# A change to a kernel

A Trainium2 kernel in Tile. Each change is traced through the code before it is run; then its result is given, and at the end why.

## The inputs

From the reference program:

~~~python
D_MODEL = 1024
BATCH = 1
SEQ = 2048
DEPTH = 1
D_MIX = 2 * D_MODEL
D_ATT = D_MIX // 2
ATT_HEAD_DIM = 64
ATT_HEADS = D_ATT // ATT_HEAD_DIM
ATT_STEPS = 128
DILATIONS = (1, 4, 16)
D_SSM = D_MIX - D_ATT
SSM_HEAD_DIM = 64
SSM_HEADS = D_SSM // SSM_HEAD_DIM
SSM_GROUPS = 2
SSM_STATE = 128
CONV_WIDTH = 4
CHUNK = 128
D_CONV = D_SSM + 2 * SSM_GROUPS * SSM_STATE
D_IN_PROJ = 4 * D_ATT + D_SSM + D_CONV + SSM_HEADS
SPLITS = (D_ATT, 2 * D_ATT, 3 * D_ATT, 4 * D_ATT, 4 * D_ATT + D_SSM, 4 * D_ATT + D_SSM + D_CONV)
NORM_EPS = 1e-5
kernel_name = 'hybrid_dilated_attn_ssd_block'
_drawn_inputs = setup_inputs
def setup_inputs(seed: int = 0) -> dict:
    key = jax.random.key(seed)
    ks = jax.random.split(key, 14)
    beta = (8.0 * DEPTH) ** -0.25
    f32 = jnp.float32
    x = jax.random.normal(ks[0], (BATCH, SEQ, D_MODEL), f32)
    col_scale = np.ones((D_IN_PROJ,), np.float32)
    col_scale[2 * D_ATT:3 * D_ATT] = beta
    col_scale[4 * D_ATT + D_SSM:4 * D_ATT + 2 * D_SSM] = beta
    w_in = jax.random.normal(ks[1], (DEPTH, D_MODEL, D_IN_PROJ), f32) * (D_MODEL ** -0.5) * jnp.asarray(col_scale)
    conv_w = jax.random.normal(ks[2], (DEPTH, CONV_WIDTH, D_CONV), f32) * (CONV_WIDTH ** -0.5)
    conv_b = 0.02 * jax.random.normal(ks[3], (DEPTH, D_CONV), f32)
    dt0 = jnp.exp(jax.random.uniform(ks[4], (DEPTH, SSM_HEADS), f32, math.log(1e-3), math.log(1e-1)))
    dt_bias = dt0 + jnp.log(-jnp.expm1(-dt0))
    a_log = jnp.log(jax.random.uniform(ks[5], (DEPTH, SSM_HEADS), f32, 1.0, 16.0))
    d_skip = 1.0 + 0.1 * jax.random.normal(ks[6], (DEPTH, SSM_HEADS), f32)
    att_norm_g = 1.0 + 0.1 * jax.random.normal(ks[7], (DEPTH, D_ATT), f32)
    ssm_norm_g = 1.0 + 0.1 * jax.random.normal(ks[8], (DEPTH, D_SSM), f32)
    w_out = jax.random.normal(ks[9], (DEPTH, D_MIX, D_MODEL), f32) * (D_MIX ** -0.5) * beta
    ln_g = 1.0 + 0.1 * jax.random.normal(ks[10], (DEPTH, D_MODEL), f32)
    ln_b = 0.02 * jax.random.normal(ks[11], (DEPTH, D_MODEL), f32)
    return {'x': x, 'w_in': w_in, 'conv_w': conv_w, 'conv_b': conv_b, 'dt_bias': dt_bias,
            'a_log': a_log, 'd_skip': d_skip, 'att_norm_g': att_norm_g, 'ssm_norm_g': ssm_norm_g,
            'w_out': w_out, 'ln_g': ln_g, 'ln_b': ln_b}
def setup_inputs(seed=0):
    import zlib
    import numpy as np
    out = dict(_drawn_inputs(seed))
    spreads = {}
    factors = {'conv_b': 3.806, 'ln_b': 2.849, 'd_skip': 2.683}
    for name, (base, spread) in spreads.items():
        noise = np.random.default_rng([zlib.crc32(name.encode()), seed]).standard_normal(out[name].shape)
        drawn = base * np.exp(spread * noise) if base else spread * noise
        out[name] = __import__('jax').numpy.asarray(drawn.astype(out[name].dtype))
    for name, factor in factors.items():
        out[name] = (out[name] * factor).astype(out[name].dtype)
    return out
~~~

## The kernel

This version passes the check below. Parts that the changes do not touch are left out, as marked.

~~~python
from contextlib import ExitStack
import numpy as np
import concourse.bass as bass
import concourse.tile as tile
from concourse import mybir
from concourse._compat import with_exitstack
F32 = mybir.dt.float32
F32R = mybir.dt.float32r
AF = mybir.ActivationFunctionType
OP = mybir.AluOpType
PSUM = bass.MemoryType.PSUM
DRAM = bass.MemoryType.DRAM
S = 2048
D = 1024
NR = 16
NJ = 128
BIG = 1.0e30
EPS = 1e-5
RR = [4 * (r % 4) + r // 4 for r in range(NR)]
OPTS = dict(schedule_with_timeline_sim=True)
ALPHA = float(np.float32(2.0 ** 0.25))
@with_exitstack
def hybrid_layer(ctx, tc, xT, xc, w52, wv, convw, convb, dtb, alog, dskp, gcol, wout,
                 lng, lnb, tabs, cst, out):
    nc = tc.nc
    def dap(t, off, ap):
        return bass.AP(tensor=t.tensor, offset=t.offset + off, ap=ap)
    ORDER = [*range(8, 16), *range(8)]
    consts = ctx.enter_context(tc.tile_pool(name="consts", bufs=1))
    dram = ctx.enter_context(tc.tile_pool(name="scr", bufs=1, space=DRAM))
    def dtile(name, shape):
        return dram.tile(shape, F32, name=name, tag=name)
# ... lines 33 to 36 left out
    d_wc = dtile("d_wc", [12, 7, 128, 1024])
    d_dt = dtile("d_dt", [128, 16, 16])
    d_xs = [dtile(f"d_xs{g}", [16, 128, 4, 128]) for g in range(2)]
    d_zs = [dtile(f"d_zs{g}", [16, 128, 2, 4, 64]) for g in range(2)]
# ... lines 41 to 50 left out
    ident = consts.tile([128, 128], F32, name="ident")
    one = consts.tile([128, 1], F32, name="one")
    nc.gpsimd.memset(one, 1.0)
    epst = consts.tile([128, 1], F32, name="epst")
    nc.gpsimd.memset(epst, EPS)
    gc = consts.tile([128, 16], F32, name="gc")
    def evac(i, o, a):
        if i % 2:
            nc.vector.tensor_copy(o, a)
        else:
            nc.scalar.copy(o, a)
    LEFT = ("B11", "T1", "B21", "T2", "B22", "T4", "T3")
    with ExitStack() as c1:
        sm = c1.enter_context(tc.tile_pool(name="sm", bufs=1))
        pp = c1.enter_context(tc.tile_pool(name="pp", bufs=5, space=PSUM))
        ss = c1.enter_context(tc.tile_pool(name="ss", bufs=3, space=PSUM))
        tri = sm.tile([128, 128], F32, name="tri")
        cw = sm.tile([128, 12, 4], F32, name="cw")
        cb = sm.tile([128, 12], F32, name="cb")
        dsk = sm.tile([128, 8], F32, name="dsk")
        tp = c1.enter_context(tc.tile_pool(name="tp", bufs=1, reuse_waits="tile"))
        def operand(nm):
            return [tp.tile([128, 4, 512], F32R, name=f"T{nm}{x}") for x in "hl"]
        def keep_T(nm, a):
            nc.sync.dma_start(d_T[0, nm][a].rearrange("p k t -> p (k t)"),
                              T0[nm][a].bitcast(F32).rearrange("p k t -> p (k t)"))
        vstage = ExitStack()
        ts = vstage.enter_context(tc.tile_pool(name="ts", bufs=1, reuse_waits="tile"))
        vp = vstage.enter_context(tc.tile_pool(name="vp", bufs=1, side="right", reuse_waits="tile"))
        T0 = {nm: operand(nm) for nm in ("B11", "B21", "B22")}
        B12 = [vp.tile([128, 4, 512], F32R, name=f"B12{x}") for x in "hl"]
        second = [operand(f"T{c}") for c in range(1, 5)]
        def x_op(k, i, a):
            if i:
                return second[k // 2][a][:, 2 * (k % 2):2 * (k % 2) + 2]
            left, right = (T0["B11"], B12) if k < 4 else (T0["B21"], T0["B22"])
            return left[a][:, k % 4], right[a][:, k % 4]
        COLS = ((0, 352), (352, 344), (696, 344))
        vw, vr, rows = {}, {}, {}
        def ask_v(pc, k):
            c0, w = COLS[pc]
            vr[k] = vp.tile([128, 352], F32, name="vraw", bufs=5)[:, 0:w]
            nc.gpsimd.dma_start(vr[k], wv[:, k, c0:c0 + w])
        def conv_v(pc, k):
            w, raw = COLS[pc][1], vr[k]
            vw[k] = vh, vl = [vp.tile([128, 352], F32R, name=f"v{p}{k}")[:, 0:w] for p in "hl"]
            nc.scalar.copy(vh, raw)
            nc.gpsimd.tensor_tensor(vl, raw, vh.bitcast(F32), op=OP.subtract)
        def ask_rows(key, src, cuts=1):
            rows[key] = st = ts.tile([128, 1024], F32, name="st", bufs=5)
            w = 1024 // cuts
            for c in range(cuts):
                nc.gpsimd.dma_start(st[:, w * c:w * c + w], src[:, w * c:w * c + w])
        def ask_x(k, i, cuts=1):
            ask_rows(("x", k, i), xT[k * 128:(k + 1) * 128, i * 1024:(i + 1) * 1024], cuts)
        def conv_x(k, i, cuts=1):
            st = rows["x", k, i].rearrange("p (a t) -> p a t", a=2)
            h, l = x_op(k, i, 0), x_op(k, i, 1)
            for c in range(2 if i == 0 or cuts == 2 else 1):
                s = slice(c, c + 1) if cuts == 2 else slice(0, 2)
                hc, lc, r = (h[c], l[c], st[:, c]) if i == 0 else (h[:, s], l[:, s], st[:, s])
                nc.scalar.copy(hc, r)
                nc.vector.tensor_tensor(lc, r, hc.bitcast(F32), op=OP.subtract)
        def v_mm(ps, pc, i, r, k):
            t = slice(r % 4 * NJ, r % 4 * NJ + NJ)
            if i:
                h, l = [x_op(k, i, a)[:, r // 4, t] for a in range(2)]
            else:
                h, l = [x_op(k, i, a)[r // 4][:, t] for a in range(2)]
            ps = ps[:, 0:COLS[pc][1]]
            nc.tensor.matmul(ps, h, vw[k][0], start=(k == 0), stop=False)
            nc.tensor.matmul(ps, h, vw[k][1], start=False, stop=False)
            nc.tensor.matmul(ps, l, vw[k][0], start=False, stop=(k == 7))
        dtj = vp.tile([128, 256], F32, name="dtj")
        def v_out(ps, pc, r):
            c0, w = COLS[pc]
            if pc == 2:
                w -= 16
                nc.vector.tensor_copy(dtj[:, 16 * r:16 * r + 16], ps[:, w:w + 16])
            vt = vp.tile([128, 352], F32, name="vt", bufs=6)[:, 0:w]
            evac(r, vt, ps[:, 0:w])
            nc.sync.dma_start(dap(d_v[0], 4 * r * D + c0, [[64 * D, 32], [D, 4], [1, w]]), vt)
        def keep_second(nm, j, a):
            t = second[j + (0 if nm == "B11" else 2)][a].rearrange("p (k f) t -> p k f t", f=2)
            nc.sync.dma_start(d_T[1, nm][a][:, 2 * j:2 * j + 2], t[:, :, int(nm == "B22")].bitcast(F32))
        def ask_sums(k):
            for h in range(2):
                kk = k + 4 * h
                ask_rows(("s", k, h), xT[kk * 128:(kk + 1) * 128, 0:1024])
        def sums_first(k, c):
            if k == 0 and c == 0:
                for n in range(1, 5):
                    T0[f"T{n}"] = operand(f"T{n}")
            r = [rows["s", k, h] for h in range(2)]
            b11, b12, b21, b22 = r[0][:, 0:512], r[0][:, 512:1024], r[1][:, 0:512], r[1][:, 512:1024]
            nm, o, a, b = (("T1", b11, b12, b11), ("T3", b12, b22, b12), ("T2", b22, b22, b11),
                           ("T4", b21, b22, b21))[c]
            h, l = [t[:, k] for t in T0[nm]]
            nc.vector.tensor_tensor(o, a, b, op=OP.subtract)
            nc.scalar.copy(h, o)
            nc.vector.tensor_tensor(l, o, h.bitcast(F32), op=OP.subtract)
        def sums_load(pool, p, k):
            r = [pool.tile([128, 1024], F32, name="st", bufs=2) for _ in range(2)]
            for h in range(2):
                kk = k + 4 * h
                nc.sync.dma_start(r[h], xT[kk * 128:(kk + 1) * 128, p * 1024:(p + 1) * 1024])
            return r
        def sums_part(pool, p, k, r, c):
            b11, b12, b21, b22 = r[0][:, 0:512], r[0][:, 512:1024], r[1][:, 0:512], r[1][:, 512:1024]
            nm, o, a, b = (("T1", b11, b12, b11), ("T3", b12, b22, b12), ("T2", b22, b22, b11),
                           ("T4", b21, b22, b21))[c]
            nc.vector.tensor_tensor(o, a, b, op=OP.subtract)
            t = pool.tile([128, 2, 512], F32R, name="to", bufs=2)
            nc.scalar.copy(t[:, 0], o)
            nc.vector.tensor_tensor(t[:, 1], o, t[:, 0].bitcast(F32), op=OP.subtract)
            nc.sync.dma_start(dap(d_T[p, nm], k * 512, [[2048, 128], [128 * 2048, 2], [1, 512]]), t.bitcast(F32))
        def split_w(e, hf, raw, t, store=True):
            g = gc[:, e:e + 1]
            nc.scalar.activation(t[:, 0], raw, AF.Copy, scale=g)
            nc.vector.scalar_tensor_tensor(t[:, 1], raw, g, t[:, 0].bitcast(F32), op0=OP.mult, op1=OP.subtract)
            put_w = lambda queue: queue.dma_start(d_wo[e][:, :, hf * 512:hf * 512 + 512], t.bitcast(F32))
            if store:
                put_w(nc.sync)
            else:
                after(2, lambda: put_w(nc.gpsimd))
        def split_row(e, hf):
            split_w(e, hf, rows["w", e][:, 512 * hf:512 * hf + 512],
                    ts.tile([128, 2, 512], F32R, name="to", bufs=3))
        plan = {}
        def at_step(n, f):
            plan.setdefault(n, []).append(f)
        order = [(i, pc, k) for i in (1, 0) for pc in range(3) for k in range(8)]
        for n, (i, pc, k) in enumerate(order):
            if n > 3:
                at_step(n - 4, lambda pc=pc, k=k: ask_v(pc, k))
                if n < 8:
                    at_step(n - 4, lambda k=k: ask_x(k, 1))
            if n > 1:
                at_step(n - 2, lambda pc=pc, k=k: conv_v(pc, k))
                if n < 8:
                    at_step(n - 2, lambda k=k: conv_x(k, 1))
        for k in range(8):
            at_step(8 + 2 * k, lambda k=k: ask_x(k, 0))
            at_step(10 + 2 * k, lambda k=k: conv_x(k, 0))
        for e in range(8):
            n = 9 + 4 * e
# ... lines 197 to 207 left out
        def first_loads():
            nc.sync.dma_start(ident, cst[:, 0:128])
            nc.sync.dma_start(tri, cst[:, 128:256])
            nc.sync.dma_start(cw, convw)
            nc.sync.dma_start(cb, convb)
            nc.sync.dma_start(dsk, dskp)
            nc.sync.dma_start(gc, gcol)
        at_step(2, first_loads)
        E = mybir.EngineType
        QUEUES = {E.PE, E.DVE, E.Activation, E.Pool}
        with tc.manual_schedule(engines=QUEUES):
            for k in range(4):
                ask_v(0, k)
                ask_x(k, 1, 2 if k == 0 else 1)
            for k in range(2):
                conv_v(0, k)
                conv_x(k, 1, 2 if k == 0 else 1)
            for n, (i, pc, k) in enumerate(order):
                if k == 0:
                    pst = [pp.tile([128, 512], F32, name="pp") for _ in range(5)]
                    pst += [ss.tile([128, 512], F32, name="ss") for _ in range(3)]
                for f in plan.pop(n, ()):
                    f()
                for r in range(8):
                    v_mm(pst[r], pc, i, r, k)
                if k == 7:
                    for r in range(8):
                        v_out(pst[r], pc, 8 * i + r)
            nc.sync.dma_start(d_dt.rearrange("j r h -> j (r h)"), dtj)
        vstage.close()
        wp = c1.enter_context(tc.tile_pool(name="wp", bufs=7, reuse_waits="tile"))
        wr = c1.enter_context(tc.tile_pool(name="wr", bufs=7, reuse_waits="tile"))
        ev = c1.enter_context(tc.tile_pool(name="ev", bufs=6, reuse_waits="tile"))
        def token_side(p):
            T = []
            def step(nm):
                def f():
                    T.append([tp.tile([128, 4, 512], F32R, name=f"T{nm}{x}") for x in "hl"])
                    for a, t in enumerate(T[-1]):
                        nc.gpsimd.dma_start(t.rearrange("p k t -> p (k t)"),
                                            d_T[p, nm][a].rearrange("p k t -> p (k t)"))
                return f
            return T, [step(nm) for nm in LEFT]
        def column_load(ct0, ct1, queue=nc.gpsimd, part=False):
            q = {}
            def load(nm, ct, h):
                q[nm] = wr.tile([128, 4, 128], F32, name="wr")
                queue.dma_start(q[nm], w52[ct][:, 4 * h:4 * h + 4, :])
            def first():
                q["S1"] = wr.tile([128, 4, 128], F32, name="wr")
                load("A11", ct0, 0)
            if part:
                return q, [lambda: load("A11", ct0, 0), lambda: load("A12", ct0, 1), lambda: load("A22", ct1, 1)]
            return q, [first, lambda: load("A12", ct0, 1), lambda: load("A22", ct1, 1), lambda: load("A21", ct1, 0)]
        SUMS = (1, 3, 4, 6)
        def column_side(q, save=None):
            W = []
            tt = lambda o, a, b, op=OP.subtract: nc.vector.tensor_tensor(q[o], q[a], q[b], op=op)
            def slot():
                W.append(wp.tile([128, 2, 4, 128], F32R, name="w"))
            def two(i, nm):
                t = W[i]
                nc.scalar.copy(t[:, 0], q[nm])
                nc.gpsimd.tensor_tensor(t[:, 1], q[nm], t[:, 0].bitcast(F32), op=OP.subtract)
                if save is not None and i in SUMS:
                    nc.sync.dma_start(d_wc[save, i], t.bitcast(F32).rearrange("p a k c -> p (a k c)"))
            def sums():
                tt("S1", "A21", "A22", OP.add)
                tt("A21", "A11", "A21")
            steps = [[], [slot, lambda: two(0, "A11")], [sums, slot, slot, lambda: two(2, "A12")],
                     [lambda: two(1, "S1")], [lambda: tt("A11", "S1", "A11")],
                     [lambda: tt("A12", "A12", "A11"), slot, lambda: two(3, "A11")],
                     [slot, lambda: two(4, "A12")], [slot, lambda: two(5, "A22")], [slot, lambda: two(6, "A21")]]
            return W, [lambda fs=fs: [f() for f in fs] for fs in steps]
        def column_reload(u, q):
            W = []
            def step(i):
                t = wp.tile([128, 2, 4, 128], F32R, name="w")
                if i in SUMS:
                    nc.gpsimd.dma_start(t.rearrange("p a k c -> p (a k c)"), d_wc[u, i])
                else:
                    nm = {0: "A11", 2: "A12", 5: "A22"}[i]
                    nc.scalar.copy(t[:, 0], q[nm])
                    nc.gpsimd.tensor_tensor(t[:, 1], q[nm], t[:, 0].bitcast(F32), op=OP.subtract)
                W.append(t)
            return W, [lambda: None] + [lambda i=i: step(i) for i in range(7)]
        later, count = {}, [0]
        def after(n, f):
            later.setdefault(count[0] + n, []).append(f)
        def flush():
            while later.get(count[0]):
                later[count[0]].pop(0)()
            count[0] += 1
        def products(W, T, fin, to=None):
            def mm(ps, i, start=True):
                w, (th, tl) = W[i], T[i]
                for k in range(4):
                    nc.tensor.matmul(ps, w[:, 0, k], th[:, k], start=start and k == 0, stop=False,
                                     skip_group_check=not start)
                    nc.tensor.matmul(ps, w[:, 0, k], tl[:, k], start=False, stop=False,
                                     skip_group_check=not start)
                    nc.tensor.matmul(ps, w[:, 1, k], th[:, k], start=False, stop=(k == 3),
                                     skip_group_check=not start)
            def keep(ps):
                e = ev.tile([128, 512], F32, name="ev")
                nc.scalar.copy(e, ps)
                return e
            def put(ci, q, a, e, op=OP.add):
                if to:
                    v = lambda x: x.rearrange("p (s j) -> p s j", j=NJ)
                    nc.vector.tensor_tensor(to(ci, q), v(a), v(e), op=op)
                else:
                    nc.vector.tensor_tensor(e, a, e, op=op)
                after(1, lambda: fin(ci, q, e))
            pa, pd, pc, pb = [pp.tile([128, 512], F32, name="pp") for _ in range(4)]
# ... lines 323 to 344 left out
        def fin_z(p, i):
            def f(ci, q, e):
                nc.scalar.activation(e, e, AF.Silu)
                s = 512 * (2 * p + q)
                nc.sync.dma_start(d_za[i + ci][:, s:s + 512], e)
            return f
        def fin_qk(p, i, to):
            def f(ci, q, e):
                s = 512 * (2 * p + q)
                nc.sync.dma_start(to[i + ci][:, s:s + 512], e)
            return f
        def fin_zs(p, i):
            t = cp.tile([128, 16, 2, 8, 8], F32, name="ez", bufs=1)
            def f(ci, q, e):
                nc.scalar.activation(t[:, :, ci, 4 * q:4 * q + 4].rearrange("p n r j -> p r n j"),
                                     e.rearrange("p (r n j) -> p r n j", r=4, j=8), AF.Silu)
                if (ci, q) == (1, 0):
                    nc.sync.dma_start(dap(d_zs[i // 4], 256 * p + i % 4 * 64,
                                          [[512, 128], [128 * 512, 16], [1, 128]]),
                                      t.rearrange("p n c r j -> p n (c r j)"))
            return f
        def fin_u(i):
            def f(ci, q, e):
                nc.sync.dma_start(d_cu[i + ci][:, q], e)
            return f
        def conv_tile(i, U):
            u = cp.tile([128, 19, NJ], F32, name="U", bufs=2)
            for tb in range(2):
                nc.gpsimd.dma_start(u[:, 3 + tb:19:4, :], d_cu[i][:, tb].rearrange("p (s j) -> p s j", j=NJ))
            nc.gpsimd.dma_start(u[:, 0, 1:NJ], d_cu[i][:, 1, 3 * NJ:4 * NJ - 1])
            nc.gpsimd.memset(u[:, 0:3, 0:1], 0.0)
            U.append(u)
        def conv_fin(i, U):
            def f(ci, q, e):
                nc.vector.tensor_copy(U[ci][:, 1 + q, 1:NJ], U[ci][:, 17 + q, 0:NJ - 1])
                if (ci, q) in ((1, 0), (0, 1)):
                    for n, g in enumerate(conv_steps(U[ci], i + ci)):
                        after((0, 1, 2, 3, 5)[n] + 4 * ci, g)
            return f
        def conv_steps(U, i):
            acc = []
            def first():
                acc.append(cp.tile([128, NR, NJ], F32, name="acc", bufs=1))
                nc.scalar.activation(acc[0], U[:, 0:16, :], AF.Copy, scale=cw[:, i, 0:1])
            def tap(j):
                return lambda: nc.vector.scalar_tensor_tensor(acc[0], U[:, j:j + 16, :], cw[:, i, j:j + 1], acc[0],
                                                              op0=OP.mult, op1=OP.add)
# ... lines 392 to 405 left out
        dts = sm.tile([128, 16, 16], F32, name="dts")
        cs = sm.tile([128, 16, 16], F32, name="cs")
        een = sm.tile([128, 16, 16], F32, name="een")
        dec = sm.tile([128, 16, 16], F32, name="dec")
        def decays(dp):
            ones = dp.tile([128, 128], F32, name="ones")
            nc.gpsimd.memset(ones, 1.0)
            dtbt = dp.tile([128, 16], F32, name="dtbt")
            nc.sync.dma_start(dtbt, dtb)
            al = dp.tile([128, 16], F32, name="al")
            nc.sync.dma_start(al, alog)
            bb = lambda a: a[:, None, :].to_broadcast([128, 16, 16])
            v3 = lambda a: a.rearrange("p (n h) -> p n h", h=16)
            xr = dp.tile([128, 16, 16], F32, name="xr")
            for r in range(NR):
                nc.sync.dma_start(xr[8 * r:8 * r + 8], dap(d_dt, r * 16, [[256, 8], [2048, 16], [1, 16]]))
            yield
            nc.vector.tensor_tensor(xr, xr, bb(dtbt), op=OP.add)
            u = dp.tile([128, 16, 16], F32, name="u")
            nc.scalar.activation(u, xr, AF.Abs)
            nc.scalar.activation(u, u, AF.Exp, scale=-1.0)
            z = dp.tile([128, 16, 16], F32, name="z")
            nc.vector.tensor_scalar(z, u, 2.0, None, op0=OP.add)
            nc.vector.reciprocal(z, z)
            nc.vector.tensor_tensor(z, z, u, op=OP.mult)
            z2 = dp.tile([128, 16, 16], F32, name="z2")
            nc.vector.tensor_tensor(z2, z, z, op=OP.mult)
            h = dp.tile([128, 16, 16], F32, name="h")
            nc.vector.tensor_scalar(h, z2, 2.0 / 17, 2.0 / 15, op0=OP.mult, op1=OP.add)
            for m in (13, 11, 9, 7, 5, 3, 1):
                nc.vector.tensor_tensor(h, h, z2, op=OP.mult)
                nc.vector.tensor_scalar(h, h, 2.0 / m, None, op0=OP.add)
            nc.vector.tensor_tensor(h, h, z, op=OP.mult)
            nc.vector.tensor_scalar(xr, xr, 0.0, None, op0=OP.max)
            nc.vector.tensor_tensor(dts, xr, h, op=OP.add)
            nc.scalar.activation(al, al, AF.Exp)
            nc.vector.tensor_scalar(al, al, -1.0, None, op0=OP.mult)
            adt = dp.tile([128, 16, 16], F32, name="adt")
            nc.vector.tensor_tensor(adt, dts, bb(al), op=OP.mult)
            yield
            pc = ss.tile([128, 512], F32, name="ss")
            a2 = adt.rearrange("p n h -> p (n h)")
            nc.tensor.matmul(pc[:, 0:256], tri, a2, start=True, stop=True)
            nc.tensor.matmul(pc[:, 256:512], ones, a2, start=True, stop=True)
            nc.vector.tensor_copy(cs, v3(pc[:, 0:256]))
            nc.vector.tensor_tensor(een, v3(pc[:, 256:512]), cs, op=OP.subtract)
            nc.scalar.activation(een, een, AF.Exp)
            nc.scalar.activation(dec, v3(pc[:, 256:512]), AF.Exp)
            yield
            pt2 = ss.tile([128, 512], F32, name="ss")
            for i in range(2):
                nc.tensor.transpose(pt2[:, i * 128:(i + 1) * 128],
                                    cs.rearrange("p n h -> p (n h)")[:, i * 128:(i + 1) * 128], ident)
            cst2 = dp.tile([128, 2, 128], F32, name="cst2")
            nc.vector.tensor_copy(cst2, pt2[:, 0:256].rearrange("p (i l) -> p i l", l=128))
            nc.sync.dma_start(dap(d_cs, 0, [[128, 128], [128 * 128, 2], [1, 128]]), cst2)
        def copy_v(b):
            nc.gpsimd.dma_start(d_v[1][b], dap(d_v[0], (b % 4 * 512 + b // 4 * 16) * D, [[64 * D, 8], [1, 16 * D]]))
# ... lines 464 to 466 left out
        def ssd_load(n, g):
            A = dict(n=n, g=g)
            A["csb"] = csb = sd.tile([128, 8, 128], F32, name="csb", bufs=1)
            A["xs"] = xs = sd.tile([128, 4, 128], F32, name="xs", bufs=2)
            nc.scalar.dma_start(xs, d_xs[g][n])
            A["bc"] = bc = sd.tile([128, 2, 128], F32, name="bc", bufs=2)
            nc.scalar.dma_start(bc, d_bc[g][:, n])
            nc.scalar.dma_start(csb, dap(d_cs, (n * 16 + g * 8) * 128, [[0, 128], [128, 8], [1, 128]]))
            return A
        def ssd1(A):
            n, g, xs, bc, csb = [A[k] for k in ("n", "g", "xs", "bc", "csb")]
            px = ss.tile([128, 512], F32, name="ss")
            for c in range(4):
                nc.tensor.transpose(px[:, c * 128:(c + 1) * 128], xs[:, c, :], ident)
            A["xdt"] = xdt = sd.tile([128, 512], F32, name="xdt")
            nc.vector.tensor_tensor(h64(xdt), h64(px), b64(dts, n, g), op=OP.mult)
            A["pb"] = pb = ss.tile([128, 512], F32, name="ss")
            nc.tensor.transpose(pb[:, 0:128], bc[:, 0, :], ident)
            nc.tensor.matmul(pb[:, 128:256], bc[:, 0, :], bc[:, 1, :], start=True, stop=True)
            if n < 15:
                A["bs"] = bs = [sd.tile([128, 128], F32R, name=f"bs{p}", bufs=2) for p in "hl"]
                nc.scalar.copy(bs[0], pb[:, 0:128])
                A["xde"] = xde = sd.tile([128, 512], F32, name="xde")
                nc.gpsimd.tensor_tensor(h64(xde), h64(xdt), b64(een, n, g), op=OP.mult)
            A["mt"] = mt = sd.tile([128, 8, 128], F32, name="mt")
            for h in range(8):
                nc.scalar.activation(mt[:, h, :], csb[:, h, :], AF.Relu, scale=-1.0,
                                     bias=cs[:, n, 8 * g + h:8 * g + h + 1])
        def ssd2(A):
            n, g, csb, mt, pb = [A[k] for k in ("n", "g", "csb", "mt", "pb")]
# ... lines 497 to 501 left out
            if n < 15:
                A["xds"] = xds = [sd.tile([128, 512], F32R, name=f"xde{p}") for p in "hl"]
                nc.scalar.copy(xds[0], A["xde"])
                nc.gpsimd.tensor_tensor(xds[1], A["xde"], xds[0].bitcast(F32), op=OP.subtract)
            if n:
                A["e2"] = e2 = sd.tile([128, 4, 128], F32, name="e2")
# ... lines 508 to 510 left out
        def ssd3(A):
            g = A["g"]
            A["xd"] = xd = sd.tile([128, 4, 128], F32, name="xd")
            A["zt"] = zt = sd.tile([128, 2, 4, 64], F32, name="zt", bufs=1)
            nc.scalar.dma_start(zt, d_zs[g][A["n"]])
        def ssd4(A):
            n, g, xdt, mt, xd = [A[k] for k in ("n", "g", "xdt", "mt", "xd")]
            if n:
                po = ss.tile([128, 512], F32, name="ss")
# ... lines 520 to 522 left out
                y = sd.tile([128, 4, 128], F32, name="y")
                nc.vector.tensor_tensor(y, v4(po), A["e2"], op=OP.mult)
                if n < 15:
                    nc.gpsimd.tensor_tensor(h64(H[g]), h64(H[g]), b64(dec, n, g), op=OP.mult)
            pd = ss.tile([128, 512], F32, name="ss")
            for h in range(8):
# ... lines 529 to 536 left out
        def ssd5(A):
            n, g, xd, zt = [A[k] for k in ("n", "g", "xd", "zt")]
            if n < 15:
                bs, xds = A["bs"], A["xds"]
                pst = ss.tile([128, 512], F32, name="ss")
                for i, (a, b) in enumerate(((0, 0), (0, 1), (1, 0))):
                    nc.tensor.matmul(pst, bs[a], xds[b], start=(i == 0), stop=(i == 2))
                if n:
                    nc.vector.tensor_tensor(H[g], H[g], pst, op=OP.add)
                else:
                    nc.vector.tensor_copy(H[g], pst)
            yz = xd.rearrange("p c (h l) -> p c h l", h=2)
            nc.vector.tensor_tensor(yz, yz, zt.rearrange("p h c l -> p c h l"), op=OP.mult)
# ... lines 550 to 558 left out
        base = {"c": 40, "s": 32, "q": 0, "k": 8, "z": 24}
        cts = [(base[k] + i, base[k] + i + 1) for _, (k, i) in jobs]
        T = [T0[nm] for nm in LEFT]
        q, steps_ = column_load(*cts[0])
        for f in steps_:
            f()
        W, prep = column_side(q)
        for f in prep:
            f()
        q, steps_ = column_load(*cts[1])
        for f in steps_:
            f()
        units = [(n, g) for n in range(16) for g in range(2)]
        spots = [7 * 23 + 63 * i // 13 if i < 13 else 7 * 32 + 4 * (i - 13) for i in range(32)]
        SSD, sd, H, q2, U2, Un = {}, None, None, None, None, None
        def ssd_plan():
            nonlocal sd, H
            cps.close()
            sd = c1.enter_context(tc.tile_pool(name="sd", bufs=1, side="right", reuse_waits="tile"))
            H = [sd.tile([128, 512], F32, name=f"H{g}") for g in range(2)]
            def load(i):
                SSD[i] = ssd_load(*units[i])
            for i, at in enumerate(spots):
                n0 = at - count[0]
                after(n0 - 3, lambda i=i: load(i))
                for d, f in ((0, ssd1), (1, ssd2), (2, ssd3), (3, ssd4), (4, ssd5)):
                    after(n0 + d, lambda i=i, f=f: f(SSD[i]))
        cps = ExitStack()
        cp = cps.enter_context(tc.tile_pool(name="cpa", bufs=1, side="right", reuse_waits="tile"))
        E = mybir.EngineType
        with tc.manual_schedule(engines={E.PE, E.DVE, E.Activation, E.Pool}):
            sub = ExitStack()
            dps = decays(sub.enter_context(tc.tile_pool(name="dtp", bufs=1, side="right", reuse_waits="tile")))
            next(dps)
            def wout_load(j):
                raw = sums.tile([128, 512], F32, name="woraw", bufs=3)
                nc.scalar.dma_start(raw, wout[j // 2 * 128:j // 2 * 128 + 128, j % 2 * 512:j % 2 * 512 + 512])
                after(3, lambda: split_w(j // 2, j % 2, raw, sums.tile([128, 2, 512], F32R, name="wot", bufs=4), False))
# ... lines 597 to 602 left out
            sums = sub.enter_context(tc.tile_pool(name="sums", bufs=1, side="right", reuse_waits="tile"))
            raws = {0: sums_load(sums, 1, 0)}
            for m, (ph, (kind, i)) in enumerate(jobs):
                p = ph % 2
                nT = T
                if m + 1 < len(jobs):
                    ph2 = jobs[m + 1][0]
                    if ph2 == 2 and ph2 == ph:
                        nW, prep = column_reload(m + 1 - 32, q)
                    else:
                        u = rest.index(jobs[m + 1][1]) if ph2 == 1 and jobs[m + 1][1] in rest[1:] else None
                        nW, prep = column_side(q, u)
                    for j, f in enumerate(prep):
                        after(j, f)
                    if ph2 != ph:
# ... lines 618 to 620 left out
                if m + 2 < len(jobs):
                    q2, steps_ = column_load(*cts[m + 2], nc.scalar, m + 2 > 32)
                    for n, f in zip((3, 4, 6, 7), steps_):
                        after(n, f)
                if 10 < m + 1 < len(jobs) and jobs[m + 1][1][0] == "c":
# ... lines 626 to 655 left out
                if m == 4:
                    sub.close()
                    sums = sub.enter_context(tc.tile_pool(name="wo", bufs=1, side="right", reuse_waits="tile"))
                if m == 9:
                    sub.close()
                    cps.close()
                    cp = cps.enter_context(tc.tile_pool(name="cpb", bufs=1, side="right", reuse_waits="tile"))
            while any(later.values()):
                flush()
    with ExitStack() as c2:
        qk = [c2.enter_context(tc.tile_pool(name=f"qk{i}", bufs=1, side="right", reuse_waits="tile")) for i in range(2)]
        stp = c2.enter_context(tc.tile_pool(name="stp", bufs=2, side="right", reuse_waits="tile"))
        cm_ = c2.enter_context(tc.tile_pool(name="cm", bufs=1, side="right", reuse_waits="tile"))
        psN = c2.enter_context(tc.tile_pool(name="psN", bufs=1, space=PSUM, reuse_waits="tile"))
        io = c2.enter_context(tc.tile_pool(name="io", bufs=1, reuse_waits="tile"))
        psS = c2.enter_context(tc.tile_pool(name="psS", bufs=4, space=PSUM, reuse_waits="tile"))
        psT = c2.enter_context(tc.tile_pool(name="psT", bufs=2, space=PSUM, reuse_waits="tile"))
        f2 = lambda a: a.rearrange("p r j -> p (r j)")
        f4 = lambda a: a.rearrange("p a b j -> p (a b j)")
        def load_pair(pr):
            A = {"pr": pr, "num": [], "tab": {}, "v": {}, "vs": {}}
            A["st"] = stp.tile([128, 192], F32, name="st")
            return A
        def load_x(A, x):
            t = qk[A["pr"] % 2].tile([128, NR, NJ], F32, name=x)
            nc.gpsimd.dma_start(f2(t), (d_q if x == "q" else d_k)[A["pr"]])
            A[x] = {0: t} if x == "q" else t
        def load_tab(A, d):
            pr = A["pr"]
            tb = A["tab"][d] = io.tile([128, 2, (128, 320, 320)[d]], F32, name=f"tb{d}", bufs=1)
            c0 = (0, 128, 448)[d]
            nc.sync.dma_start(tb, tabs[2 * pr:2 * pr + 2, :, c0:c0 + tb.shape[2]].rearrange("h p c -> p h c"))
        def load_v(A, x, d):
            o, t, c0 = int(x == "vs"), io.tile([128, 16, 128], F32, name=x, bufs=3), A["pr"] * 128
            A[x][d] = t
            if d == 0:
                for j in range(4):
                    nc.gpsimd.dma_start(t[j:128:4], dap(d_v[0], j * D + c0, [[64 * D, 32], [4 * D, 16], [1, 128]]))
            else:
                nc.gpsimd.dma_start(t[:, 0:16 - o], dap(d_v[d % 2], 64 * o * D + c0,
                                                        [[D, 128], [128 * D, 16 - o], [1, 128]]))
        def stat(A, k, d, h, blk):
            kh = 2 * k + h
            if d == 0:
                c = kh * 16 + blk
            elif d == 1:
                c = 64 + blk // 4 * 16 + kh * 4 + blk % 4
            else:
                c = 128 + kh * 16 + blk
            return A["st"][:, c:c + 1]
        def first(d, qd, b):
            return d == 0 or qd == 0 and (d == 1 or b == 0)
        def permute(A, d):
            src, t = A["q"][0], io.tile([128, 16, 128], F32, name="ex", bufs=3)
# ... lines 710 to 720 left out
        def cols(d, qd, half, i):
            w = 128 if first(d, qd, 2 * i + half) else 192
            return slice(384 - w, 384) if i else slice(0, w)
        def keys(A, d, qd, bq, h, a):
            k, f = A["k"][64 * h:64 * h + 64], first(d, qd, bq)
            if d == 0:
                return k[:, 4 * qd + bq, :]
            w = 16 if d == 1 else 4
            j = 2 * w * (qd if d == 1 else 4 * qd + bq)
            lo, hi = (j, j + 2 * w) if f else (j + w * (a - 2), j + w * (a + 1))
            k = k[:, 4 * bq:4 * bq + 4, lo:hi] if d == 1 else k[:, :, lo:hi]
            return k.rearrange("p r (c j) -> p c r j", j=4)
        def scores(A, d, qd, half):
            P = io.tile([128, 2, 512], F32, name="P", bufs=3)
            tab = A["tab"][d]
            sp = [psS.tile([128, 512], F32, name="S") for h in range(2)]
            for i in range(2):
                blk, cs = 4 * qd + 2 * i + half, cols(d, qd, half, i)
                for h in range(2):
                    for a in range(2):
                        o, kv = sp[h][64 * a:64 * a + 64, cs], keys(A, d, qd, 2 * i + half, h, a)
                        if d:
                            o = o.rearrange("p (c r j) -> p c r j", r=kv.shape[2], j=4)
                        nc.tensor.matmul(o, A["q"][d][64 * h:64 * h + 64, blk, 64 * a:64 * a + 64], kv,
                                         start=True, stop=True)
            for h in range(2):
                for i in range(2):
                    blk, cs = 4 * qd + 2 * i + half, cols(d, qd, half, i)
                    t = tab[:, h, 0:128] if cs.stop - cs.start == 128 else tab[:, h, 128:320]
                    nc.vector.tensor_tensor_reduce(P[:, h, cs], sp[h][:, cs], t, -0.125, 3.0e38, OP.add, OP.min,
                                                   accum_out=stat(A, 0, d, h, blk))
            for h in range(2):
                for i in range(2):
                    blk, cs = 4 * qd + 2 * i + half, cols(d, qd, half, i)
                    p = P[:, h, cs]
                    nc.scalar.activation(p, p, AF.Exp, bias=stat(A, 0, d, h, blk), scale=-1.0,
                                         accum_out=stat(A, 1, d, h, blk))
            return P
        def warm(A):
            ps = psT.tile([128, 512], F32, name="T")
            x = A["k"]
            for n in range(2):
                nc.tensor.matmul(ps, x[:, 0, :], x[:, 4:8, :].rearrange("p r j -> p (r j)"), start=True, stop=True)
        def transposes(d, qd, half, P):
            tp = psT.tile([128, 2, 2, 128], F32, name="T")
# ... lines 766 to 768 left out
            pt = io.tile([128, 2, 2, 128], F32, name="PT", bufs=4)
# ... lines 770 to 773 left out
            tc_ = psT.tile([128, 2, 2, 128], F32, name="T")
            for h in range(2):
                nc.tensor.transpose(tc_[:, 0, h], P[:, h, 128:256], ident)
            pc = io.tile([128, 2, 128], F32, name="PC", bufs=2)
# ... lines 778 to 780 left out
        def values(A, d, qd, half, pts):
            pt, pc = pts
            if half == 0:
                if qd == 0:
                    A["num"].append(cm_.tile([128, NR, NJ], F32, name="num", bufs=6))
                A["N"] = [psN.tile([128, 512], F32, name=f"N{i}") for i in range(2)]
# ... lines 787 to 789 left out
            def mm(o, l, r, start):
                nc.tensor.matmul(o, l, r, start=start, stop=True, skip_group_check=True)
# ... lines 792 to 822 left out
        def statistics(A, part):
            pr, st, dst = A["pr"], A["st"], d_st[A["pr"]]
            w = (128, 64)[part]
            ps = psT.tile([128, 512], F32, name="T")
            nc.tensor.transpose(ps[0:w, 0:128], st[:, 128 * part:128 * part + w], ident)
            t = cm_.tile([128, 128], F32, name="sT", bufs=1)
# ... lines 829 to 842 left out
        def gather(A):
            cm = A["cm"] = cm_.tile([128, 3, 2, 32], F32, name="cm")
            nc.gpsimd.dma_start(cm, dap(d_st[A["pr"]], 0, [[32, 128], [2 * S, 6], [1, 32]]))
        def weights(A, part):
            m_, s_ = A["cm"][:, :, 0], A["cm"][:, :, 1]
            if part == 0:
                mm = A["mm"] = cm_.tile([128, 32], F32, name="mm")
# ... lines 850 to 861 left out
        def combine(A, k):
# ... lines 863 to 867 left out
            if k in (0, 1, 3):
                d = k - k // 2
                wb = A["wb"] = cm_.tile([128, NR, NJ], F32, name="wb", bufs=3)
# ... lines 871 to 879 left out
            elif last:
                for i in range(4):
                    u7.append(io.tile([128, 2, 2, 128], F32, name="PT", bufs=4).rearrange("p a b t -> p (a b) t"))
                    eng.tensor_tensor(u7[i].rearrange("p n (r j) -> p r n j", j=8), pv(A["acc"])[:, :, 4 * i:4 * i + 4],
                                      pv(zt7)[:, :, 4 * i:4 * i + 4], op=OP.mult)
            else:
                zt = cm_.tile([128, NR, NJ], F32, name="wb", bufs=3)
                nc.sync.dma_start(f2(zt), d_za[pr])
                u = f2(cm_.tile([128, NR, NJ], F32, name="wb", bufs=3))
# ... lines 889 to 893 left out
        W, SP, u7, free, os_ = {}, {}, [], [], []
        def big(name, dt=F32R):
            pool, n = ring[name]
            return f2(pool.tile([128, NR, NJ], dt, name=name.split("_")[0], bufs=n))
        def load_w(e, hf, name=None):
            if name:
                W[e] = big(name).rearrange("p (a c) -> p a c", a=2)
            s = slice(0, D) if hf is None else slice(hf * 512, hf * 512 + 512)
            nc.gpsimd.dma_start(W[e][:, :, s], d_wo[e][:, :, s])
        def row():
            return f2(io.tile([128, 2, 512], F32, name="P", bufs=3))
        def part(t, a):
            return t[:, a * D:a * D + D].rearrange("p (c t) -> p c t", t=128)
        def fetch_raw(n, br, u=None):
            u = raw[n, br] = (row() if u is None else u).rearrange("p (c t) -> p c t", t=128)
            queue = nc.gpsimd if (n, br) in ((3, 1), (0, 0), (1, 0)) else nc.sync
            if br:
                for g in range(2):
                    queue.dma_start(u[:, 4 * g:4 * g + 4], d_us[g][n])
            else:
                queue.dma_start(u[:, 0:7], d_ua[n])
        def split(n, br, cs=slice(0, 8), parts=(0, 1)):
            if (n, br) not in SP:
                SP[n, br] = free.pop(0)
            u, t = raw[n, br], SP[n, br]
            if not br and cs.stop == 8:
                nc.vector.tensor_copy(u[:, 7, :], u7[n // 4][:, n % 4])
            if 0 in parts:
                nc.scalar.copy(part(t, 0)[:, cs], u[:, cs])
            if 1 in parts:
                (nc.gpsimd if (n, br) == (0, 1) else nc.vector).tensor_tensor(
                    part(t, 1)[:, cs], u[:, cs], part(t, 0)[:, cs].bitcast(F32), op=OP.subtract)
        def squares(n, br):
            u = raw.pop((n, br))
            nc.scalar.activation(u, u, AF.Square)
            tbs.append(tbs.pop(0))
            sr[n, br] = f2(io.tile([128, 2, 128], F32, name=tbs[0], bufs=1))[:, 0:128]
            nc.vector.tensor_reduce(sr[n, br], u.rearrange("p c t -> p t c"), axis=mybir.AxisListType.X, op=OP.add)
        def residual(n):
            o = O[n] = os_[n // 2][:, n % 2 * D:n % 2 * D + D] if n < 4 else O.pop(n - 4)
            (nc.gpsimd if n < 4 else nc.sync).dma_start(o, xc[n * 128:(n + 1) * 128, :])
        def scaled(n):
            nc.scalar.activation(O[n], O[n], AF.Copy, scale=ALPHA)
# ... lines 937 to 939 left out
        def product(n, br, hf):
# ... lines 941 to 943 left out
            name, pool = banks[0]
            banks.append(banks.pop(0))
            ps = pool.tile([128, 512], F32, name=name)
            for e in range(8):
# ... lines 948 to 951 left out
            if hf:
                free.append(SP.pop((n, br)))
                return ps
            pns.append(pns.pop(0))
            pn = psN.tile([128, 512], F32, name=pns[0])
            nc.tensor.matmul(pn[:, 0:1], sr.pop((n, br)), one, start=True, stop=True)
            r = small[:, 8 * n + br:8 * n + br + 1]
            nc.scalar.activation(r, pn[:, 0:1], AF.Sqrt, bias=epst, scale=1.0 / D)
            nc.vector.reciprocal(r, r)
            return ps
        def add(n, br, hf, ps):
            r, o = small[:, 8 * n + br:8 * n + br + 1], O[n][:, hf * 512:hf * 512 + 512]
            nc.vector.scalar_tensor_tensor(o, ps, r, o, op0=OP.mult, op1=OP.add)
# ... lines 965 to 986 left out
        O = {}
        pairs = {}
        STEPS = {(0, 0, 0): (None, "v", 0, 2), (0, 0, 1): (None, "vs", 0, 2), (1, 0, 0): (0, "q", 1),
                 (1, 1, 0): (1, "k", 1), (1, 2, 0): (2, "v", 1, 0), (1, 3, 0): (3, None, 0), (2, 0, 0): (None, "v", 1, 1),
                 (2, 1, 0): (4, "vs", 1, 1), (2, 2, 0): (5, None, 0)}
        LOADS = {(0, 0, 1): ((8, None, "k_0"), (9, None, "q_0")), (1, 0, 0): ((10, None, "ex"),),
# ... lines 993 to 996 left out
        TA = 2
        E = mybir.EngineType
        with tc.manual_schedule(engines={E.PE, E.DVE, E.Activation, E.Pool}):
            for i in range(len(todo) + TA + 1):
# ... lines 1001 to 1020 left out
                if i > TA:
                    pr, d, qd, half = todo[i - TA - 1]
                    values(pairs[pr], d, qd, half, pts.pop(i - TA - 1))
                    if (d, qd, half) == (1, 3, 1):
                        statistics(pairs[pr], 0)
# ... lines 1026 to 1052 left out
                    if at == (2, 0, 0):
                        zt7 = cm_.tile([128, NR, NJ], F32, name="num", bufs=6)
                        nc.gpsimd.dma_start(f2(zt7), d_za[7])
                        X = big("ex", F32)
# ... lines 1057 to 1063 left out
            A = pairs[7]
            small = stp.tile([128, 192], F32, name="st")
# ... lines 1066 to 1082 left out
            adds = []
            for i, (k, hf) in enumerate(items):
                n, br = ops[k]
                ps = product(n, br, hf)
# ... lines 1087 to 1090 left out
                if i == 2:
                    for j in range(2):
                        scaled(j)
                    add(*adds.pop(0))
                    add(*adds.pop(0))
                if i > 4:
                    while adds:
                        add(*adds.pop(0))
                if br == 0 and hf:
                    norm(n)
# ... lines 1101 to 1116 left out
                if i == 4:
                    for j in range(3, 6):
                        combine(A, j)
                    for e, name in enumerate(("num", "vs", "v", "wb", "num", "wb", "num")):
                        load_w(1 + e, 0, name)
                        if e == 2:
# ... lines 1123 to 1140 left out
    def fill(lo, qpos, kpos, dil):
        steps = qpos - kpos
        ok = (steps >= 0) & (steps <= 128)
        for h in range(16):
            t[h, :, lo:lo + steps.shape[1]] = np.where(ok, np.float32(-8.0) * slopes[h] * (steps * dil).astype(np.float32),
                                                       np.float32(-8.0 * BIG))
# ... lines 1147 to 1156 left out
def _consts():
    c = np.zeros((128, 256), np.float32)
    p = np.arange(128)
    tl = 16 * (p % 8) + np.array(RR)[p // 8]
    c[:, 0:128] = np.eye(128)
    c[:, 128:256] = tl[:, None] <= tl[None, :]
    return c
def _arrays(x, w_in, conv_w, conv_b, dt_bias, a_log, d_skip, att_norm_g, ssm_norm_g, w_out, ln_g, ln_b):
    A = {}
# ... lines 1166 to 1183 left out
def kernel(**inputs):
# ... lines 1185 to 1188 left out
    args = [nc.dram_tensor(n, a.shape, mybir.dt.from_np(a.dtype), kind="ExternalInput").ap()
            for n, a in arrays.items()]
    args.append(nc.dram_tensor("out_0_dram", (S, D), F32, kind="ExternalOutput").ap())
# ... lines 1192 to 1197 left out
~~~

## The check

Each version is built for the chip and then run in the instruction-level simulator with its race detector on. The run must end, and the outputs must be finite and agree with the reference within bounds. A version can fail by a data race, a semaphore race, a deadlock, NaN or inf, wrong values, a read of memory that it has not written, or a refusal by the build. The simulator fills memory that was never written with NaN and refuses most reads of bytes that still belong to an earlier tile. Tile gives a tile its slot at its first write; tiles of one tag take their slots in the order in which the code first writes them, while other ready work may be reordered; a deadlock over slots is found when the kernel is built.

## Change 1, to the kernel above

~~~diff
--- before.py
+++ after.py
@@ -74,8 +74,8 @@
         def keep_T(nm, a):
             nc.sync.dma_start(d_T[0, nm][a].rearrange("p k t -> p (k t)"),
                               T0[nm][a].bitcast(F32).rearrange("p k t -> p (k t)"))
-        vstage = ExitStack()
-        ts = vstage.enter_context(tc.tile_pool(name="ts", bufs=1, reuse_waits="tile"))
+        vstage, early = ExitStack(), ExitStack()
+        ts = early.enter_context(tc.tile_pool(name="ts", bufs=1, reuse_waits="tile"))
         vp = vstage.enter_context(tc.tile_pool(name="vp", bufs=1, side="right", reuse_waits="tile"))
         T0 = {nm: operand(nm) for nm in ("B11", "B21", "B22")}
         B12 = [vp.tile([128, 4, 512], F32R, name=f"B12{x}") for x in "hl"]
@@ -89,7 +89,7 @@
         vw, vr, rows = {}, {}, {}
         def ask_v(pc, k):
             c0, w = COLS[pc]
-            vr[k] = vp.tile([128, 352], F32, name="vraw", bufs=5)[:, 0:w]
+            vr[k] = vp.tile([128, 352], F32, name="vraw", bufs=3)[:, 0:w]
             nc.gpsimd.dma_start(vr[k], wv[:, k, c0:c0 + w])
         def conv_v(pc, k):
             w, raw = COLS[pc][1], vr[k]
@@ -213,31 +213,6 @@
             nc.sync.dma_start(dsk, dskp)
             nc.sync.dma_start(gc, gcol)
         at_step(2, first_loads)
-        E = mybir.EngineType
-        QUEUES = {E.PE, E.DVE, E.Activation, E.Pool}
-        with tc.manual_schedule(engines=QUEUES):
-            for k in range(4):
-                ask_v(0, k)
-                ask_x(k, 1, 2 if k == 0 else 1)
-            for k in range(2):
-                conv_v(0, k)
-                conv_x(k, 1, 2 if k == 0 else 1)
-            for n, (i, pc, k) in enumerate(order):
-                if k == 0:
-                    pst = [pp.tile([128, 512], F32, name="pp") for _ in range(5)]
-                    pst += [ss.tile([128, 512], F32, name="ss") for _ in range(3)]
-                for f in plan.pop(n, ()):
-                    f()
-                for r in range(8):
-                    v_mm(pst[r], pc, i, r, k)
-                if k == 7:
-                    for r in range(8):
-                        v_out(pst[r], pc, 8 * i + r)
-            nc.sync.dma_start(d_dt.rearrange("j r h -> j (r h)"), dtj)
-        vstage.close()
-        wp = c1.enter_context(tc.tile_pool(name="wp", bufs=7, reuse_waits="tile"))
-        wr = c1.enter_context(tc.tile_pool(name="wr", bufs=7, reuse_waits="tile"))
-        ev = c1.enter_context(tc.tile_pool(name="ev", bufs=6, reuse_waits="tile"))
         def token_side(p):
             T = []
             def step(nm):
@@ -403,10 +378,6 @@
                     t = d_bc[i % 2]
                     nc.sync.dma_start(dap(t, ((i - 8) // 2) * 128, [[4096, 128], [256, 16], [1, 128]]), o2)
             return [first, tap(1), tap(2), tap(3), last]
-        dts = sm.tile([128, 16, 16], F32, name="dts")
-        cs = sm.tile([128, 16, 16], F32, name="cs")
-        een = sm.tile([128, 16, 16], F32, name="een")
-        dec = sm.tile([128, 16, 16], F32, name="dec")
         def decays(dp):
             ones = dp.tile([128, 128], F32, name="ones")
             nc.gpsimd.memset(ones, 1.0)
@@ -558,13 +529,47 @@
         jobs += [(2, x) for x in rest]
         base = {"c": 40, "s": 32, "q": 0, "k": 8, "z": 24}
         cts = [(base[k] + i, base[k] + i + 1) for _, (k, i) in jobs]
+        E = mybir.EngineType
+        QUEUES = {E.PE, E.DVE, E.Activation, E.Pool}
+        with tc.manual_schedule(engines=QUEUES):
+            for k in range(4):
+                if k > 1:
+                    conv_v(0, k - 2)
+                    conv_x(k - 2, 1, 2 if k == 2 else 1)
+                ask_v(0, k)
+                ask_x(k, 1, 2 if k == 0 else 1)
+            for n, (i, pc, k) in enumerate(order):
+                if k == 0:
+                    pst = [pp.tile([128, 512], F32, name="pp") for _ in range(5)]
+                    pst += [ss.tile([128, 512], F32, name="ss") for _ in range(3)]
+                for f in plan.pop(n, ()):
+                    f()
+                if n == 42:
+                    early.close()
+                    wp = c1.enter_context(tc.tile_pool(name="wp", bufs=7, reuse_waits="tile"))
+                    wr = c1.enter_context(tc.tile_pool(name="wr", bufs=7, reuse_waits="tile"))
+                    q, steps_ = column_load(*cts[0])
+                    for f in steps_:
+                        f()
+                    W, prep = column_side(q)
+                if n > 43:
+                    for f in prep[:4 if n == 45 else 2]:
+                        f()
+                    del prep[:4 if n == 45 else 2]
+                for r in range(8):
+                    v_mm(pst[r], pc, i, r, k)
+                if k == 7:
+                    for r in range(8):
+                        v_out(pst[r], pc, 8 * i + r)
+            nc.sync.dma_start(d_dt.rearrange("j r h -> j (r h)"), dtj)
+        vstage.close()
+        ev = c1.enter_context(tc.tile_pool(name="ev", bufs=6, reuse_waits="tile"))
+        late = c1.enter_context(tc.tile_pool(name="late", bufs=1))
+        dts = late.tile([128, 16, 16], F32, name="dts")
+        cs = late.tile([128, 16, 16], F32, name="cs")
+        een = late.tile([128, 16, 16], F32, name="een")
+        dec = late.tile([128, 16, 16], F32, name="dec")
         T = [T0[nm] for nm in LEFT]
-        q, steps_ = column_load(*cts[0])
-        for f in steps_:
-            f()
-        W, prep = column_side(q)
-        for f in prep:
-            f()
         q, steps_ = column_load(*cts[1])
         for f in steps_:
             f()
~~~

### Trace

1. Hunks in order.
 - H1: pool `ts` (tags `st` x5, `to` x3) moves from `vstage` to a new stack `early`.
 - H2: tag `vraw` in `vp` goes from `bufs=5` to `bufs=3`.
 - H3: the v-stage block, `vstage.close()` and the opening of `wp`, `wr`, `ev` leave this place.
 - H4: `dts`, `cs`, `een`, `dec` leave `sm`.
 - H5: the v-stage block returns after `cts`. Its prologue is interleaved. At `n == 42` it closes `early`, opens `wp`/`wr`, issues `column_load(*cts[0])` and builds `column_side(q)`; `prep` runs from n = 44. `ev` and a new pool `late` (four [128,16,16] tiles) open after `vstage.close()`. The old unscheduled load and prep of `cts[0]` are removed.

2. H2, steady state. For order index n, the conversion lands in plan step n-2 and the request in n-4. Step m therefore receives `conv_v` of index m+2 (appended when n = m+2) and then `ask_v` of m+4 (appended when n = m+4). At m = 0: convert 2, ask 4. Raws alive at that ask are 2 (being read), 3 and 4, which is three slots. Raw 4 takes the slot of raw 1, whose conversion stands in the prologue. At m = 20, raw 24 takes the slot of raw 21, converted at step 19. At m = 43 the last ask is 47, reusing 44, converted at step 42. Every reuse follows its last reader in program order, so no slot cycle arises.

3. H2, prologue. Would four asks before any conversion starve three slots? The new loop does k=0 ask 0, k=1 ask 1, k=2 conv 0 then ask 2, k=3 conv 1 then ask 3. Ask 3 needs slot 0, and its readers `nc.scalar.copy(vh, raw)` and the Pool subtraction are already queued. On Pool the order is DMA v0, x0, v1, x1, subtract v0, DMA v2; that subtract waits only for the ACT copy and DMA v0, both ahead of it. `st` has five slots for at most five requests through step 0. Overwriting `vr[k]` by an ask eight indices later also follows its conversion. Closed.

4. H1, does anything use `ts` after n = 42? Printed users: `ask_x` at 8+2k (last 22), `conv_x` at 10+2k (last 24), and a loop over e starting at `n = 9 + 4 * e`, last base 37. The offsets of `split_row`, `ask_sums` and `sums_first` lie in lines 197 to 207, left out, so their last step is unknown. Step 42's own plan entries run before `early.close()`. No printed line reaches past 42; this stays an open unknown and not a finding.

5. H5, pool nesting. The left side holds `consts`, `sm`, `tp`, `ts`; `vp` is on the right. At n = 42 `ts` is the top left pool, so closing it and opening `wp`, `wr` there keeps stack order, and `vp` stays open. `ev` and `late` come after `vstage.close()`.

6. H5, space at n = 42, in bytes per partition.
 - `consts`: 512 + 32 + 32 + 64 = 640 with 32-byte padding.
 - `sm`: 512 + 192 + 64 + 32 = 800.
 - `tp`: 14 x 8192 = 114688.
 - `vp`: B12 16384, vraw 3 x 1408 = 4224, v 16 x 1408 = 22528, dtj 1024, vt 6 x 1408 = 8448; sum 52608.
 - `wp`: 7 x 4096 = 28672. `wr`: 7 x 2048 = 14336.
 - Total 211744. The Trainium skill's SBUF page gives 224 KiB less 16 KiB of descriptor scratch, about 208 KiB, leaving about 1,100. The 2816 saved in `vraw` and the 4096 moved out of `sm` are both needed. The visible sum fits, though tightly; any tile in a left-out line would count against it.

7. Space later. Left side: 640 + 800 + 114688 + 43008 + `ev` 12288 + `late` 4096 = 175520. Before the change the same four tiles sat in `sm`, so the sum left for `cpa`, `dtp`, `sums`, `sd` is identical. No growth.

8. H5, bytes reused. `wp` (28672) covers `st` (20480) and part of `to` (12288); `wr` covers the rest of `to` and then previously free bytes. Both pools have `reuse_waits="tile"`. The first new writers are the Pool DMAs of `load` and `nc.scalar.copy(t[:, 0], q[nm])`. They must wait for splits on ACT/DVE and for the `d_wo` stores on sync; Tile places those waits, and the printed accessors precede n = 42. Those accessors wait on nothing issued after 42, so no cycle forms.

9. H5, prep count. `column_side` returns nine steps. n = 44 runs and deletes 2, n = 45 takes 4, n = 46 takes 2, n = 47 takes the one left. Sum 9, so W holds seven tiles after n = 47.
 Order: A11 split at 44; sums, S1 split, `A11 = S1 - A11`, then `A12 = A12 - A11` with `two(3)` at 45, after `two(2, "A12")`; `two(4)`, `two(5)` at 46; `two(6, "A21")` at 47. The dataflow is the removed loop's order.

10. `wr` slots. First set: A11, A12, A22, A21 by DMA, S1 at its DVE add: 5 of 7. `column_load(*cts[1])` then needs four DMA slots: two free, the others after releases by readers already issued at n ≤ 47. Its S1 is written later, in the main schedule. No waiting ring.

11. Names. `column_load`, `column_side`, `cts` and `count` are defined before the moved block; `wp`, `wr` are bound at n = 42 before `steps_` run. `column_side` binds its own `q`, so the later rebinding of `q` for `cts[1]` does not redirect W. `ev` is first used in `keep`, in the later schedule. `decays` and `ssd1` read `dts`, `cs` as closures, called only afterwards.

12. H4, `late` lacks `reuse_waits="tile"` and lies at 171424 to 175520, over bytes of the closed `vp` (from about 160,200). Could an unordered write hit a `vt` store in flight? Tile generates the dependencies of slot reuse; all `vp` accessors, the last being the `dtj` store, are traced before the first write `nc.vector.tensor_tensor(dts, xr, h, op=OP.add)`. `cs`, `een`, `dec` are written in `decays` in full before SSD reads them. Here the coarser wait looks only backwards, so it cannot ring.

13. Operand legality: Pool takes only SBUF operands in `two`, and PSUM banks stay at 5 + 3. No new instruction form appears.

14. Weighing. No certain fault stands. The riskiest new access is the Pool load into `wr` over old `ts` bytes at n = 42, closed by Tile's waits with printed users ending earlier; next is the margin of about 1,100 bytes. The forecast is that the build accepts it and results agree.

Verdict before the run: it passes the check (chance of passing: 83 in 100).

### Result

The version passed the check.

## Why change 1 passed

A near version deadlocked:

~~~text
DeadlockException: Deadlock detected!
Tile vraw_201 (needed by I-202, InstDMACopy from kernel.py::93) is waiting for a slot of tag 'vraw' (without tag= or offset=, a tile's tag is its name) of pool 'vp' (bufs=3); all of that tag's slots are held by vraw_188, vraw_193, vraw_197.
If the tiles on a line above must be live at the same time, raise bufs= for their tag or give some of them another tag.
  line 1197, in kernel: with tile.TileContext(nc, **OPTS) as tc:
~~~

From that version to this one:

~~~diff
--- before.py
+++ after.py
@@ -534,9 +534,9 @@
         with tc.manual_schedule(engines=QUEUES):
             for k in range(4):
+                if k > 1:
+                    conv_v(0, k - 2)
+                    conv_x(k - 2, 1, 2 if k == 2 else 1)
                 ask_v(0, k)
                 ask_x(k, 1, 2 if k == 0 else 1)
-            for k in range(2):
-                conv_v(0, k)
-                conv_x(k, 1, 2 if k == 0 else 1)
             for n, (i, pc, k) in enumerate(order):
                 if k == 0:
~~~

The easiest place to break was the prologue. `vraw` now has `bufs=3`, and the prologue asks for four raw tiles, k = 0 to 3. A tile takes its slot at its first write, the `nc.gpsimd.dma_start` in `ask_v`, and a slot comes free only after its tile's last reader. Those readers are `nc.scalar.copy(vh, raw)` and the Pool subtraction in `conv_v`.

Under `tc.manual_schedule`, with Pool among its engines, Pool keeps the written order. In this version `conv_v(0, k - 2)` stands before `ask_v(0, k)` when `k > 1`, so raw 0 has both readers issued before raws 2 and 3 are asked for, and the fourth ask takes raw 0's slot.

The near version asked for all four first and converted afterwards. Its message says `vraw_201` waits while `vraw_188, vraw_193, vraw_197` hold all three slots: very likely the fourth ask against the first three. The release of the first needed a Pool subtraction queued behind the waiting Pool DMA. The two versions differ only in that order.

The steady loop keeps the same rule: step m runs `conv_v` of m+2 before `ask_v` of m+4. The rule comes from the message and the code.

On a chip. No chip run of this version is shown, and a pass in the simulator leaves that open.

The trace in hindsight. The forecast was right. Step 3 decided it: it took the four asks against three slots and found the subtraction of raw 0 queued ahead of the ask that reuses its slot.

In step 2, "Raw 4 takes the slot of raw 1, whose conversion stands in the prologue" is right, and "Raws alive at that ask are 2 (being read), 3 and 4" also holds, so nothing there is false. Recounted, step 6 gives 211744 and a margin of about 1,100, and step 9 gives 2 + 4 + 2 + 1 = 9.

Step 4 rested on left-out lines for the last user of `ts`; the pass settles that doubt and the space doubt of step 6 for the build. Step 12 leaned on Tile's ordering of reused bytes, which the pass supports.

To carry over. When a change lowers `bufs` for a tag under a manual schedule, count the prologue's first writes against the slots, and check that each reused slot's last reader is queued before the write that needs it on the same engine.
